# A change to a kernel

A Trainium2 kernel in raw Bass. Each change is traced through the code before it is run; then its result is given, and at the end why.

## The inputs

From the reference program:

~~~python
D_MODEL = 2048
BATCH = 1
SEQ = 256
DEPTH = 2
N_MIXERS = 2
N_GLA_LAYERS = (DEPTH + 1) // 2
N_FOX_LAYERS = DEPTH // 2
GLA_HEADS = 4
GLA_KEY_DIM = D_MODEL // 2
GLA_VAL_DIM = D_MODEL
GLA_HEAD_K = GLA_KEY_DIM // GLA_HEADS
GLA_HEAD_V = GLA_VAL_DIM // GLA_HEADS
GLA_GATE_RANK = 16
GLA_GATE_TEMP = 16.0
GLA_CHUNK = 64
GLA_IN = 2 * GLA_KEY_DIM + 2 * GLA_VAL_DIM + GLA_GATE_RANK
FOX_HEAD_DIM = 128
FOX_HEADS = D_MODEL // FOX_HEAD_DIM
FOX_BLOCK = 128
FOX_IN = 4 * D_MODEL + FOX_HEADS
D_FF = ((8 * D_MODEL + 2) // 3 + 255) // 256 * 256
RMS_EPS = 1e-6
kernel_name = "hybrid_gla_fox_interleaved"
_drawn_inputs = setup_inputs
def setup_inputs(seed: int = 0) -> dict:
    key = jax.random.key(seed)
    ks = jax.random.split(key, 17)
    f32 = jnp.float32
    def nrm(k, shape, scale):
        return jax.random.normal(k, shape, f32) * scale
    D = D_MODEL
    return {
        "x": nrm(ks[0], (BATCH, SEQ, D), 1.0),
        "norm_mix": 1.0 + nrm(ks[1], (DEPTH, D), 0.02),
        "norm_ffn": 1.0 + nrm(ks[2], (DEPTH, D), 0.02),
        "gla_w_in": nrm(ks[3], (N_GLA_LAYERS, D, GLA_IN), D ** -0.5),
        "gla_w_g2": nrm(ks[4], (N_GLA_LAYERS, GLA_GATE_RANK, GLA_KEY_DIM), GLA_GATE_RANK ** -0.5),
        "gla_b_g2": nrm(ks[5], (N_GLA_LAYERS, GLA_KEY_DIM), 0.02),
        "gla_o_gain": 1.0 + nrm(ks[6], (N_GLA_LAYERS, GLA_HEAD_V), 0.02),
        "gla_w_o": nrm(ks[7], (N_GLA_LAYERS, GLA_VAL_DIM, D), GLA_VAL_DIM ** -0.5),
        "fox_w_in": nrm(ks[8], (N_FOX_LAYERS, D, FOX_IN), D ** -0.5),
        "fox_b_f": 1.0 + nrm(ks[9], (N_FOX_LAYERS, FOX_HEADS), 0.1),
        "fox_q_gain": 1.0 + nrm(ks[10], (N_FOX_LAYERS, FOX_HEAD_DIM), 0.02),
        "fox_k_gain": 1.0 + nrm(ks[11], (N_FOX_LAYERS, FOX_HEAD_DIM), 0.02),
        "fox_w_o": nrm(ks[12], (N_FOX_LAYERS, D, D), D ** -0.5),
        "ffn_w_gate": nrm(ks[13], (DEPTH, D, D_FF), D ** -0.5),
        "ffn_w_up": nrm(ks[14], (DEPTH, D, D_FF), D ** -0.5),
        "ffn_w_down": nrm(ks[15], (DEPTH, D_FF, D), D_FF ** -0.5),
    }
def setup_inputs(seed=0):
    import zlib
    import numpy as np
    out = dict(_drawn_inputs(seed))
    spreads = {}
    factors = {'norm_ffn': 3.019,
     'gla_b_g2': 8.0,
     'gla_o_gain': 4.389,
     'fox_b_f': 36.2,
     'fox_q_gain': 32.992,
     'fox_k_gain': 34.592}
    for name, (base, spread) in spreads.items():
        noise = np.random.default_rng([zlib.crc32(name.encode()), seed]).standard_normal(out[name].shape)
        drawn = base * np.exp(spread * noise) if base else spread * noise
        out[name] = __import__('jax').numpy.asarray(drawn.astype(out[name].dtype))
    for name, factor in factors.items():
        out[name] = (out[name] * factor).astype(out[name].dtype)
    return out
~~~

## The kernel

This version passes the check below. Parts that the changes do not touch are left out, as marked.

~~~python
from contextlib import ExitStack
import numpy as np
import concourse.bass as bass
from concourse import mybir
F32 = mybir.dt.float32
F32R = mybir.dt.float32r
U32 = mybir.dt.uint32
ALU = mybir.AluOpType
ACT = mybir.ActivationFunctionType
AX = mybir.AxisListType
P = 128
Q = 32
SLOTS = 4
KC_CHUNK = 2
N = 512
TB = 2
# ... lines 17 to 19 left out
class Lin:
    def __init__(self, base, per=0, reg=None):
        self.base, self.per, self.reg = base, per, reg
    def __add__(self, k):
        return Lin(self.base + k, self.per, self.reg)
    def __mul__(self, k):
        return Lin(self.base * k, self.per * k, self.reg)
    def rounds(self):
        assert self.per % SLOTS == 0
        return Lin(self.base // SLOTS, self.per // SLOTS, self.reg)
    @property
    def v(self):
        return self.base if self.reg is None else self.reg * self.per + self.base
def wait(eng, sem, count):
    if count.reg is not None or count.base > 0:
        eng.wait_ge(sem, count.v)
def build(nc, x, norm_mix, norm_ffn, gla_w_in, gla_w_g2, gla_b_g2, gla_o_gain, gla_w_o,
          fox_w_in, fox_b_f, fox_q_gain, fox_k_gain, fox_w_o, w_gate, w_up, w_down, out):
    S, D = x.shape[1], x.shape[2]
    KC = D // P
    DT = D // N
    CH = KC // KC_CHUNK
    DFF = w_gate.shape[2]
    FT = DFF // N
    HC = DFF // P
    HCH = HC // KC_CHUNK
# ... lines 46 to 49 left out
    GH = D // HV
# ... lines 51 to 53 left out
    QT = KD // N
    assert S == TB * P and HV == N and HD == P and R == FH == 16
    C = {}
    c = 0
    for name, chunks in (("gla_in", (2 * QT + 2 * DT) * CH), ("gla_o", DT * CH), ("ffn0", 2 * FT * CH),
                         ("down0", DT * HCH), ("fox_in", 4 * DT * CH), ("fox_o", DT * CH),
                         ("ffn1", 2 * FT * CH), ("down1", DT * HCH)):
        C[name] = c
        c += chunks
        assert c % SLOTS == 0
    G = {}
    g = 0
    for name, tiles in (("gla_y", GH), ("gla_o", DT), ("ffn0", FT),
# ... lines 67 to 72 stand in the diff
    with ctx:
        def sb(name, shape, dt=F32):
            return ctx.enter_context(nc.sbuf_tensor(name, shape, dt))
        def sem(name):
            return ctx.enter_context(nc.semaphore(name))
# ... lines 78 to 83 stand in the diff
        w_hi = sb("w_hi", [P, SLOTS, KC_CHUNK * N], F32R)
        w_lo = sb("w_lo", [P, SLOTS, KC_CHUNK * N], F32R)
        stage = sb("stage", [P, TB, N])
# ... lines 87 to 92 stand in the diff
        b_f = sb("b_f", [FH, 1])
        ones = sb("ones", [P, R])
        nhalf = sb("nhalf", [P, TB * FH])
        sumsq = sb("sumsq", [P, 4, TB, DT])
        rstd = sb("rstd", [P, 4, TB])
# ... lines 98 to 102 left out
        narrow = sb("narrow", [R, S])
        diag = sb("diag", [P, TB, P])
        ohr = sb("o_rstd", [P, GH, TB])
        grstd = sb("gla_rstd", [P, TB])
        qrstd = sb("gla_q_rstd", [P, TB])
# ... lines 108 to 113 stand in the diff
            return nc.alloc_sbuf_tensor_at(name, shape, dt, offset=base + offset)
        K = 1024
        ht_hi = at("ht_hi", [P, HC, S], 0, F32R)
        ht_lo = at("ht_lo", [P, HC, S], 44 * K, F32R)
        hraw = at("ht_raw", [P, N // P, S], 88 * K)
# ... lines 119 to 142 left out
        ac = at("gla_ac", [P, GH, P], 86 * K)
# ... lines 144 to 157 left out
        acc = ctx.enter_context(nc.psum_tensor("acc", [P, 2, TB, N], F32))
        tp = ctx.enter_context(nc.psum_tensor("tp", [P, 4, S], F32))
        wk = ctx.enter_context(nc.psum_tensor("wk", [P, 2, N], F32))
        wk4 = wk[:, :, :].rearrange("p b (f t) -> p (b f) t", t=S)
        landed = [sem(f"chunk_landed_{s}") for s in range(SLOTS)]
        hi_done, lo_done, chunk_used = sem("hi_done"), sem("lo_done"), sem("chunk_used")
        x_landed = [sem(f"x_landed_{h}") for h in range(CH)]
        half_turned, half_hi, half_lo = sem("x_half_turned"), sem("x_half_hi"), sem("x_half_lo")
        rows_summed, last_stored = sem("last_rows_summed"), sem("last_rows_stored")
# ... lines 167 to 172 left out
        staged, turned, tp_hi, tp_lo = sem("staged"), sem("turned"), sem("tp_hi_read"), sem("tp_lo_read")
# ... lines 174 to 192 left out
        fqk_staged, fqk_turned, k_scaled = sem("fox_qk_staged"), sem("fox_qk_turned"), sem("fox_k_scaled")
        c_ready, c_stored, bias_landed, bias_ready = (sem("minus_c_ready"), sem("minus_c_stored"),
                                                      sem("bias_landed"), sem("bias_ready"))
        qk_mm, prob_done, max_done, prob_turned, pT_done = (sem("logits"), sem("prob_done"), sem("max_done"),
# ... lines 197 to 202 stand in the diff
        @block.sync
        def _(sp):
            def load(src, row, col, c, j):
                slot = j % SLOTS
                wait(sp, lo_done, c + (j - SLOTS + 1))
                sp.dma_start(
                    raw[:, slot, :].rearrange("p (k n) -> p k n", n=N),
                    src[row:row + KC_CHUNK * P, bass.ds(col, N) if not isinstance(col, int) else slice(col, col + N)]
                    .rearrange("(k p) n -> p k n", p=P)).then_inc(landed[slot], 16)
            def project(src, col0, tiles, c0):
                with sp.Fori(0, tiles // 2) as i:
                    for j in range(2 * CH):
                        load(src, j % CH * KC_CHUNK * P, i * (2 * N) + (col0 + j // CH * N),
                             Lin(c0, 2 * CH, i), j)
            def swiglu(layer, c_up, c_down):
                with sp.Fori(0, FT) as i:
# ... lines 219 to 228 stand in the diff
                    .then_inc(x_landed[h], 16)
            x_before = {0: (0,), 1: (1,), 2: (2,), 3: (3,), 4: (4, 5), 5: (6,), 6: (7,)}
            for j in range(2 * CH):
                for h in x_before.get(j, ()):
# ... lines 233 to 241 left out
            for b in range(TB):
                sp.wait_ge(staged, G["ffn1"] + FT + DT + b)
                sp.dma_start(out[0, b * P:(b + 1) * P, (DT - 1) * N:DT * N], stage[:, b, :]).then_inc(last_stored, 16)
            sp.wait_ge(last_stored, 16 * TB)
        @block.tensor
        def _(pe):
            def turn(n, second=ident):
                wait(pe, tp_hi, n)
                wait(pe, tp_lo, n)
                wait(pe, staged, n + 1)
# ... lines 252 to 256 left out
            def tile(pair, c, off, hi, lo, chunks=CH, turn_n=None, mid=None, before=None, ready=None,
                     rows_first=False, second=ident):
                for j in range(chunks):
                    if before is not None:
                        before(j)
                    if ready is not None and j == chunks - 2:
                        pe.wait_ge(tp_hi, ready)
                        pe.wait_ge(tp_lo, ready)
# ... lines 265 to 269 left out
                    if j == 6 and turn_n is not None:
                        wait(pe, tp_hi, turn_n + 1)
                        wait(pe, tp_lo, turn_n + 1)
                    slot = (c.base + off + j) % SLOTS
                    wait(pe, lo_done, c + (off + j + 1))
                    order = [(r, b) for r in range(KC_CHUNK) for b in range(TB)]
                    if rows_first and j == chunks - 1:
                        order = [(r, b) for b in range(TB) for r in range(KC_CHUNK)]
                    for r, b in order:
                        k = j * KC_CHUNK + r
                        wh = w_hi[:, slot, r * N:(r + 1) * N]
                        wl = w_lo[:, slot, r * N:(r + 1) * N]
                        o = acc[:, pair, b, :]
                        xh, xl = hi[:, k, b * P:(b + 1) * P], lo[:, k, b * P:(b + 1) * P]
                        pe.matmul(o, xh, wh, start=(k == 0), stop=False)
                        pe.matmul(o, xh, wl, start=False, stop=False)
                        last = pe.matmul(o, xl, wh, start=False, stop=(k == chunks * KC_CHUNK - 1))
# ... lines 287 to 292 stand in the diff
                for k in range(KC):
                    w = hl[:, k * NW:k * NW + P]
                    pe.matmul(wk[:, 0, 0:S], w, xt_hi[:, k, :], start=(k == 0), stop=False)
                    last = pe.matmul(wk[:, 0, 0:S], w, xt_lo[:, k, :], start=False, stop=(k == KC - 1))
# ... lines 297 to 304 left out
            def out_and_ffn(c_o, g_o, c_up, g_up, c_down, g_down, second):
# ... lines 306 to 308 left out
                tile(0, Lin(c_up), 0, xt_hi, xt_lo, turn_n=Lin(g_up - 1))
                tile(1, Lin(c_up), CH, xt_hi, xt_lo)
                with pe.Fori(1, FT) as i:
                    cc = Lin(c_up, 2 * CH, i)
                    tile(0, cc, 0, xt_hi, xt_lo)
# ... lines 314 to 322 stand in the diff
                    pe.wait_ge(half_lo, h - 1)
                pe.wait_ge(x_landed[h], 16)
                if h == 0:
                    pe.wait_ge(flip_made, 1)
# ... lines 327 to 367 left out
            def level_product(m):
                kind = levels[m]
# ... lines 370 to 479 left out
        def _(ac):
            chain = [0]
            def link(ins):
                ins.then_inc(act_chain, 1)
                chain[0] += 1
                ac.wait_ge(act_chain, chain[0])
            def hi(c, j):
                slot = (c.base + j) % SLOTS
                cj = c + j
                wait(ac, landed[slot], cj.rounds() * 16 + 16)
                wait(ac, chunk_used, cj + (1 - SLOTS))
                nc.scalar.activation(w_hi[:, slot, :], raw[:, slot, :], ACT.Copy).then_inc(hi_done, 1)
            def tile(c, off, empty, turned_tile=None, mid=None, chunks=CH, after_8=None, swapped_tile=None):
                for j in range(3):
                    hi(c, off + j)
                if empty is not None:
                    empty()
                for j in range(3, 7):
                    hi(c, off + j)
                if turned_tile is not None:
                    turned_tile()
                if mid is not None:
                    mid()
                hi(c, off + 7)
                if swapped_tile is not None:
                    swapped_tile()
                if chunks > CH:
                    if after_8 is not None:
                        after_8()
                    long_tail(c, off)
            def long_tail(c, off):
                with ac.Fori(0, 3) as i:
                    for j in range(SLOTS):
# ... lines 513 to 518 stand in the diff
                    ac.wait_ge(staged, n + 1)
                elif t:
                    ac.wait_ge(squared, t)
                for b in range(TB):
                    last = nc.scalar.activation(act[:, b, :], src[:, b, :], ACT.Square,
                                                accum_out=sumsq[:, norm, b, t:t + 1])
                last.then_inc(squared, 1)
            def turn_x(n, gain, t, src=tp):
                ac.wait_ge(turned, n + 1)
                for kk in range(4):
                    k = 4 * t + kk
                    last = nc.scalar.activation(xt_hi[:, k, :], src[:, kk, :], ACT.Copy,
                                                scale=gcol[:, gain + k:gain + k + 1])
                last.then_inc(tp_hi, 1)
            def turn_h(n, t):
                wait(ac, turned, n + 1)
                nc.scalar.activation(ht_hi[:, bass.ds(t.v * 4, 4), :] if t.reg is not None
                                     else ht_hi[:, 4 * t.base:4 * t.base + 4, :],
                                     hraw[:, :, :], ACT.Copy).then_inc(tp_hi, 1)
            def turn_y(n, t, gain):
                ac.wait_ge(turned, n + 1)
                if gain is None:
                    nc.scalar.activation(yt_hi[:, 4 * t:4 * t + 4, :], tp[:, :, :], ACT.Copy).then_inc(tp_hi, 1)
# ... lines 542 to 545 left out
                last.then_inc(tp_hi, 1)
            def scaled(dst, pair, used, scale, func, done, free=None):
                wait(ac, chunk_used, used)
                if free is not None:
                    wait(ac, turned, free)
# ... lines 551 to 554 left out
            def narrow_split(src, hl, which):
                ac.wait_ge(narrow_landed[which], 16)
                nc.scalar.activation(hl[:, :], src[:, :], ACT.Copy).then_inc(narrow_hi, 1)
            def narrow_read(which):
                ac.wait_ge(narrow_mm, which + 1)
                nc.scalar.activation(narrow[:, :], wk[0:R, 0, 0:S], ACT.Copy)
                nc.scalar.activation(narrow_low[:, :], wk[Q:Q + R, 0, 0:S], ACT.Copy).then_inc(narrow_out, 1)
            def out_and_ffn(c_o, g_o, c_up, g_up, c_down, g_down, norm, first, first_turn, after):
                gain = (0, GAIN_FFN0, 0, GAIN_FFN1)[norm]
                for t in range(DT):
                    tile(Lin(c_o), t * CH, first if t == 0 else lambda: squares(g_o + t - 1, norm, t - 1),
# ... lines 566 to 574 stand in the diff
                        last = nc.scalar.activation(act[:, b, :], acc[:, 0, b, :], ACT.Silu,
                                                    scale=rstd[:, norm, b:b + 1])
# ... lines 577 to 596 stand in the diff
                             src.rearrange("(k p) r -> p k r", p=P)).then_inc(narrow_landed[which], 16)
            rows = [(GAIN_MIX0, norm_mix.rearrange("l (k p) -> (l k) p", p=P)),
                    (GAIN_FFN0, norm_ffn.rearrange("l (k p) -> (l k) p", p=P)),
                    (GAIN_O, gla_o_gain[0].rearrange("(k p) -> k p", p=P)),
# ... lines 601 to 632 left out
            c0 = Lin(C["gla_in"])
# ... lines 634 to 809 left out
        def _(ve):
            chain = [0]
            def link(ins):
                ins.then_inc(dve_chain, 1)
                chain[0] += 1
                ve.wait_ge(dve_chain, chain[0])
            def lo(c, j):
                slot = (c.base + j) % SLOTS
                wait(ve, hi_done, c + (j + 1))
                nc.vector.tensor_tensor(w_lo[:, slot, :], raw[:, slot, :], w_hi[:, slot, :].bitcast(F32),
                                        ALU.subtract).then_inc(lo_done, 1)
# ... lines 821 to 844 left out
            def add_x(n, m, pair, used, t, saved):
                ve.wait_ge(chunk_used, used)
                ve.wait_ge(turned, n)
                if m is not None:
                    ve.wait_ge(squared, m)
                if saved:
                    ve.wait_ge(x_saved, saved)
                nc.vector.tensor_tensor(stage[:, :, :], acc[:, pair, :, :], xres[:, :, t * N:(t + 1) * N],
                                        ALU.add).then_inc(staged, 1)
            def turn_x(n, gain, t, src=tp):
                ve.wait_ge(tp_hi, n + 1)
                for kk in range(4):
                    k = 4 * t + kk
                    last = nc.vector.scalar_tensor_tensor(
                        out=xt_lo[:, k, :], in0=src[:, kk, :], scalar=gcol[:, gain + k:gain + k + 1],
                        in1=xt_hi[:, k, :].bitcast(F32), op0=ALU.mult, op1=ALU.subtract)
                last.then_inc(tp_lo, 1)
            QUADS = [(i, j) for i in range(4) for j in range(4)]
            def swap_h(n, first, count):
                if first == 0:
                    wait(ve, staged, n + 1)
                    wait(ve, tp_hi, n)
                    wait(ve, tp_lo, n)
                src = stage[:, :, :].rearrange("p b (k c) -> p b k c", c=P)
                dst = hraw[:, :, :].rearrange("p k (b t) -> p b k t", t=P)
                for i, j in QUADS[first:first + count]:
                    last = nc.vector.transpose(dst[32 * j:32 * j + 32, :, :, 32 * i:32 * i + 32],
                                               src[32 * i:32 * i + 32, :, :, 32 * j:32 * j + 32])
                if first + count == len(QUADS):
                    last.then_inc(turned, 1)
            def turn_h(n, t):
                wait(ve, turned, n + 1)
                wait(ve, tp_hi, n + 1)
# ... lines 878 to 883 stand in the diff
                    nc.vector.tensor_tensor(yt_lo[:, 4 * t:4 * t + 4, :], tp[:, :, :],
                                            yt_hi[:, 4 * t:4 * t + 4, :].bitcast(F32),
                                            ALU.subtract).then_inc(tp_lo, 1)
# ... lines 887 to 892 left out
                last.then_inc(tp_lo, 1)
            def narrow_split(src, hl, which):
                ve.wait_ge(narrow_hi, which + 1)
                w, v = (t[:, 0:KC * NW].rearrange("p (k r) -> p k r", r=NW) for t in (src, hl))
                nc.vector.tensor_tensor(v[:, :, Q:Q + R], w[:, :, 0:R], v[:, :, 0:R].bitcast(F32),
                                        ALU.subtract).then_inc(narrow_lo, 1)
            def sum_narrow(which):
                ve.wait_ge(narrow_out, which + 1)
                nc.vector.tensor_tensor(narrow[:, :], narrow[:, :], narrow_low[:, :],
                                        ALU.add).then_inc(narrow_sum, 1)
                ve.wait_ge(narrow_sum, which + 1)
            def out_and_ffn(c_o, g_o, c_up, g_up, c_down, g_down, m, norm, first, first_turn, saved):
                gain = (0, GAIN_FFN0, 0, GAIN_FFN1)[norm]
                def add_o(t):
                    add_x(g_o + t, m + t if t else None, t % 2, c_o + (t + 1) * CH, t, saved + t)
                def four_swaps(n):
                    return lambda j: swap_h(n, 4 * (j - 3), 4) if 3 <= j < 7 else None
                tile(Lin(c_o), 0, first, first_turn)
                for t in range(1, DT):
                    tile(Lin(c_o), t * CH, lambda: add_o(t - 1), swaps=four_swaps(Lin(g_o + t - 1)),
                         swapped_tile=lambda: turn_x(g_o + t - 1, gain, t - 1, hraw))
                def hidden(i):
                    wait(ve, chunk_used, Lin(c_up + (i.base + 1) * 2 * CH, i.per * 2 * CH, i.reg))
                    wait(ve, gate_done, i + ((norm // 2) * FT + 1))
                    wait(ve, turned, i + g_up)
                    if i.reg is None and i.base == 0:
                        ve.wait_ge(squared, m + DT)
                        ve.wait_ge(x_saved, saved + DT)
                        ve.wait_ge(rstd_ready, norm + 1)
                    for b in range(TB):
                        last = nc.vector.scalar_tensor_tensor(
                            out=stage[:, b, :], in0=acc[:, 1, b, :], scalar=rstd[:, norm, b:b + 1],
                            in1=act[:, b, :], op0=ALU.mult, op1=ALU.mult)
                    last.then_inc(staged, 1)
                tile(Lin(c_up), 0, lambda: add_o(3), lambda: turn_x(g_o + 3, gain, 3))
                tile(Lin(c_up), CH)
                def gate_swaps(n):
                    return lambda j: swap_h(n, 2 * (j - 3), 2) if j >= 3 else None
# ... lines 931 to 955 stand in the diff
            c0 = Lin(C["gla_in"])
            def half_x(h):
                ve.wait_ge(half_hi, h + 1)
                for kk in range(KC_CHUNK):
# ... lines 960 to 965 left out
            def swap_qk(t, first, count):
# ... lines 967 to 969 left out
                src = stage[:, :, :].rearrange("p b (k c) -> p b k c", c=P)
                dst = (qT if t < QT else kT)[:, f:f + 4, :].rearrange("p k (b t) -> p b k t", t=P)
# ... lines 972 to 1149 left out
            for t in range(2, 2 * DT):
                tile(Lin(cf), t * CH, fz_read if t == 3 else None, None, minus_c if t == 4 else None,
                     swaps=head_swaps(t - 2, t - 1))
# ... lines 1153 to 1177 left out
            def stage_fy(g):
# ... lines 1179 to 1187 left out
                last.then_inc(staged, 1)
# ... lines 1189 to 1199 left out
            def after1(t):
                if (t, 2) in jobs:
                    jobs[t, 2]()
            tile(Lin(C_FV), 0, None, None, jobs.get((0, 1)), swaps=head_swaps(6, 7))
# ... lines 1204 to 1211 stand in the diff
                    ve.wait_ge(out_stored, 16 * t)
                nc.vector.tensor_tensor(stage[:, :, :], acc[:, t % 2, :, :], xres[:, :, t * N:(t + 1) * N],
                                        ALU.add).then_inc(staged, 1)
            out_and_ffn(C["fox_o"], G["fox_o"], C["ffn1"], G["ffn1"], C["down1"], None, 12, 3,
                        lambda: after1(2 * DT - 1), lambda: turn_y(fy + 3, 3, None), 8)
            last = slice((DT - 1) * N, DT * N)
            for b in range(TB):
                if b == 0:
                    ve.wait_ge(rows_summed, 1)
                    ve.wait_ge(out_stored, 16 * (DT - 1))
                else:
                    ve.wait_ge(chunk_used, C["down1"] + DT * HCH)
                nc.vector.tensor_tensor(stage[:, b, :], acc[:, (DT - 1) % 2, b, :], xres[:, b, last],
                                        ALU.add).then_inc(staged, 1)
        @block.gpsimd
        def _(po):
            chain = [0]
            def link(ins):
                ins.then_inc(pool_chain, 1)
                chain[0] += 1
                po.wait_ge(pool_chain, chain[0])
# ... lines 1233 to 1338 left out
            for t in range(DT - 1):
                po.wait_ge(staged, G["ffn1"] + FT + t + 1)
# ... lines 1341 to 1343 left out
_INS = ['x', 'norm_mix', 'norm_ffn', 'gla_w_in', 'gla_w_g2', 'gla_b_g2', 'gla_o_gain', 'gla_w_o',
        'fox_w_in', 'fox_b_f', 'fox_q_gain', 'fox_k_gain', 'fox_w_o', 'ffn_w_gate', 'ffn_w_up', 'ffn_w_down']
def kernel(**inputs):
    import numpy as _np
# ... lines 1348 to 1354 stand in the diff
        arrays[f"in_{name}_dram"] = a
        args.append(nc.dram_tensor(f"in_{name}_dram", a.shape, _mybir.dt.from_np(a.dtype), kind="ExternalInput").ap())
    args.append(nc.dram_tensor("out_0_dram", inputs["x"].shape, _mybir.dt.float32, kind="ExternalOutput").ap())
# ... lines 1358 to 1360 left out
~~~

## The check

Each version is built for the chip and then run in the instruction-level simulator with its race detector on. The run must end, and the outputs must be finite and agree with the reference within bounds. A version can fail by a data race, a semaphore race, a deadlock, NaN or inf, wrong values, a read of memory that it has not written, or a refusal by the build. The simulator fills memory that was never written with NaN and refuses most reads of bytes that still belong to an earlier tile.

## Change 1, to the kernel above

~~~diff
--- before.py
+++ after.py
@@ -67,6 +67,17 @@
                         ("down0", DT), ("fox_y", DT), ("fox_o", DT), ("ffn1", FT)):
         G[name] = g
         g += tiles
+    SEVEN = 4
+    ORDER = [("one", 0, j) for j in range(SEVEN, SEVEN + 6)]
+    for j in range(SEVEN):
+        ORDER += [("seven", 0, j), ("seven", 1, j)]
+        if j + 1 < SEVEN:
+            ORDER += [("one", 0, SEVEN + 6 + 4 * j + m) for m in range(4)]
+    ORDER += [("one", 0, j) for j in range(SEVEN + 6 + 4 * (SEVEN - 1), HCH)]
+    ORDER += [("one", 1, j) for j in range(SEVEN, HCH)]
+    assert len(ORDER) == 2 * HCH and SEVEN % 2 == 0
+    SEVENS = [n for n, (kind, t, j) in enumerate(ORDER) if kind == "seven" and t == 0]
+    DONE = SEVENS[-1] + 6
     C_GV = C["gla_in"] + 2 * QT * CH
     C_FV = C["fox_in"] + 2 * DT * CH
     ctx = ExitStack()
@@ -78,6 +89,10 @@
         ALIGN = 2048
         sb("pad", [P, (-(-(-nc.sbuf_base // 32) * 32)) % ALIGN // 4])
         xres = sb("xres", [P, TB, D])
+        s_hi = [sb(f"sum_hi{i}", [P, 2, 4, P], F32R) for i in range(SEVEN // 2)]
+        s_at = [nc.sbuf_base]
+        sb("sum_lo0_room", [P, 1024])
+        xt_at = nc.sbuf_base
         xt_hi = sb("xt_hi", [P, KC, S], F32R)
         xt_lo = sb("xt_lo", [P, KC, S], F32R)
         raw = sb("raw", [P, SLOTS, KC_CHUNK * N])
@@ -87,6 +102,7 @@
         act = sb("act", [P, TB, N])
         ident = sb("ident", [P, P])
         flip = sb("flip", [P, P])
+        s_at.append(nc.sbuf_base)
         masks = sb("masks", [P, len(LEVELS) + 1, P])
         grow = sb("grow", [84, P])
         gcol = sb("gcol", [P, 84])
@@ -108,6 +124,15 @@
         gtot = sb("gla_last_gate", [P, GF, 2])
         base = -(-nc.sbuf_base // 512) * 512
         room = [0]
+        def over(name, shape, address, dt=F32):
+            return nc.alloc_sbuf_tensor_at(name, shape, dt, offset=address)
+        s_raw = [over(f"sum_raw{i}", [P, 2, 4, P], a) for i, a in enumerate(s_at)]
+        s_lo = [over(f"sum_lo{i}", [P, 2, 4, P], a, F32R) for i, a in enumerate(s_at)]
+        xt_half = 4 * KC * S // 2
+        d_hi = over("diff_hi", [P, 4, N], xt_at + xt_half, F32R)
+        d_lo = over("diff_lo", [P, 4, N], xt_at + 3 * xt_half, F32R)
+        d_raw = over("diff_raw", [P, 4, N], xt_at + 3 * xt_half)
+        u_sum = over("product_sums", [P, 4, N], xt_at + 3 * xt_half)
         def at(name, shape, offset, dt=F32):
             size = 4 * int(np.prod(shape[1:]))
             room[0] = max(room[0], offset + size)
@@ -197,6 +222,11 @@
                                                             sem("prob_turned"), sem("prob_T_done"))
         neg_made = sem("causal_mask_made")
         fv_done, og_done, pv_mm, rec_done = sem("fox_v_done"), sem("og_done"), sem("pv_product"), sem("rec_done")
+        sum_raw, sum_hi, sum_lo = sem("sums_made"), sem("sums_high"), sem("sums_low")
+        diff_raw, diff_hi, diff_lo, diff_used = (sem("differences_made"), sem("differences_high"),
+                                                 sem("differences_low"), sem("seven_products"))
+        p1_read, u_made, x_joined = sem("first_product_read"), sem("product_sums_made"), sem("x_joined")
+        seven_acc = [tp[:, 2 * i:2 * i + 2, :].rearrange("p a t -> p (a t)") for i in range(2)]             + [wk[:, i, :] for i in range(2)]
         block = ctx.enter_context(nc.Block())
         GAIN_MIX0, GAIN_MIX1, GAIN_FFN0, GAIN_FFN1, GAIN_O, BIAS_G, GAIN_QK = 0, 16, 32, 48, 64, 68, 76
         ROW_LOADS = 5
@@ -219,10 +249,9 @@
                     for j in range(2 * CH):
                         load((w_gate, w_up)[j // CH][layer], j % CH * KC_CHUNK * P, i * N,
                              Lin(c_up, 2 * CH, i), j)
-                with sp.Fori(0, DT // 2) as i:
-                    for j in range(2 * HCH):
-                        load(w_down[layer], j % HCH * KC_CHUNK * P, i * (2 * N) + j // HCH * N,
-                             Lin(c_down, 2 * HCH, i), j)
+                for i in range(DT // 2):
+                    for n, (kind, t, j) in enumerate(ORDER):
+                        load(w_down[layer], j * KC_CHUNK * P, i * (2 * N) + t * N, Lin(c_down + 2 * HCH * i), n)
             def load_x(h):
                 s = slice(h * KC_CHUNK * P, (h + 1) * KC_CHUNK * P)
                 sp.dma_start(xres[:, :, s], x[0, :, s].rearrange("(b p) n -> p b n", p=P)) \
@@ -287,6 +316,62 @@
                         if rows_first and j == chunks - 1 and (r, b) == (KC_CHUNK - 1, 0):
                             last.then_inc(rows_summed, 1)
                     last.then_inc(chunk_used, 1)
+            def three(o, xh, xl, wh, wl, start, stop):
+                pe.matmul(o, xh, wh, start=start, stop=False)
+                pe.matmul(o, xh, wl, start=False, stop=False)
+                return pe.matmul(o, xl, wh, start=False, stop=stop)
+            def seven_products(c, n, j, step, first, last):
+                a, b = (c + n) % SLOTS, (c + n + 1) % SLOTS
+                i, jj = j // 2, j % 2
+                k = KC_CHUNK * j
+                block0, block1 = slice(0, P), slice(P, S)
+                upper, lower = slice(0, N), slice(N, 2 * N)
+                pe.wait_ge(lo_done, c + n + 2)
+                if first:
+                    pe.wait_ge(sum_lo, SEVEN // 2 * (step // (DT // 2 * SEVEN) + 1))
+                three(seven_acc[0], ht_hi[:, k, block0], ht_lo[:, k, block0], w_hi[:, a, upper], w_lo[:, a, upper],
+                      first, last)
+                three(acc[:, 0, 0, :], ht_hi[:, k + 1, block0], ht_lo[:, k + 1, block0], w_hi[:, a, lower],
+                      w_lo[:, a, lower], False, last).then_inc(chunk_used, 1)
+                three(acc[:, 1, 0, :], s_hi[i][:, jj, 3, :], s_lo[i][:, jj, 3, :], w_hi[:, b, lower],
+                      w_lo[:, b, lower], first, False).then_inc(chunk_used, 1)
+                pe.wait_ge(diff_lo, step + 1)
+                three(seven_acc[1], s_hi[i][:, jj, 0, :], s_lo[i][:, jj, 0, :], d_hi[:, 0, :], d_lo[:, 0, :],
+                      first, last)
+                three(seven_acc[3], s_hi[i][:, jj, 2, :], s_lo[i][:, jj, 2, :], d_hi[:, 1, :], d_lo[:, 1, :],
+                      first, last)
+                three(seven_acc[2], s_hi[i][:, jj, 1, :], s_lo[i][:, jj, 1, :], d_hi[:, 2, :], d_lo[:, 2, :],
+                      first, last)
+                three(acc[:, 0, 1, :], ht_hi[:, k + 1, block1], ht_lo[:, k + 1, block1], d_hi[:, 3, :],
+                      d_lo[:, 3, :], False, last).then_inc(diff_used, 1)
+            def down(c, layer, ready):
+                for pp in range(DT // 2):
+                    c0 = c + pp * 2 * HCH
+                    for n, (kind, t, j) in enumerate(ORDER):
+                        if kind == "seven":
+                            if t == 0:
+                                seven_products(c0, n, j, (layer * (DT // 2) + pp) * SEVEN + j, j == 0,
+                                               j == SEVEN - 1)
+                            continue
+                        if pp == 0 and t == 0 and j == HCH - 2:
+                            pe.wait_ge(tp_hi, ready)
+                            pe.wait_ge(tp_lo, ready)
+                        slot = (c0 + n) % SLOTS
+                        pe.wait_ge(lo_done, c0 + n + 1)
+                        ends = t == 1 and j == HCH - 1
+                        final = ends and layer == 1 and pp == DT // 2 - 1
+                        order = [(r, b) for r in range(KC_CHUNK) for b in range(TB)]
+                        if final:
+                            order = [(r, b) for b in range(TB) for r in range(KC_CHUNK)]
+                        for r, b in order:
+                            k = KC_CHUNK * j + r
+                            rows, cols = slice(b * P, (b + 1) * P), slice(r * N, (r + 1) * N)
+                            begins = r == 0 and (n == 0 or (t == 1 and b == 1 and j == SEVEN))
+                            last = three(acc[:, t, b, :], ht_hi[:, k, rows], ht_lo[:, k, rows], w_hi[:, slot, cols],
+                                         w_lo[:, slot, cols], begins, ends and r == KC_CHUNK - 1)
+                            if final and (r, b) == (KC_CHUNK - 1, 0):
+                                last.then_inc(rows_summed, 1)
+                        last.then_inc(chunk_used, 1)
             def narrow_product(hl, which):
                 pe.wait_ge(narrow_lo, which + 1)
                 pe.wait_ge(gains_ready, 2)
@@ -314,9 +399,7 @@
                     tile(1, cc, CH, xt_hi, xt_lo)
                 pe.wait_ge(tp_hi, g_up + FT - 1)
                 pe.wait_ge(tp_lo, g_up + FT - 1)
-                for t in range(DT):
-                    tile(t % 2, Lin(c_down), t * HCH, ht_hi, ht_lo, HCH,
-                         ready=g_up + FT if t == 0 else None, rows_first=g_down is None and t == DT - 1)
+                down(c_down, int(g_down is None), g_up + FT)
             def half_turn(h):
                 if h >= 2:
                     pe.wait_ge(half_hi, h - 1)
@@ -513,6 +596,31 @@
                         hi(Lin(c.base + off + 8, SLOTS, i), j)
                 for j in range(20, HCH):
                     hi(c, off + j)
+            def sums_hi(i):
+                ac.wait_ge(sum_raw, i + 1)
+                nc.scalar.activation(s_hi[i % (SEVEN // 2)][:, :, :, :], s_raw[i % (SEVEN // 2)][:, :, :, :],
+                                     ACT.Copy).then_inc(sum_hi, 1)
+            def read_p1(g):
+                ac.wait_ge(diff_used, (g + 1) * SEVEN)
+                nc.scalar.activation(u_sum[:, 0, :], seven_acc[0], ACT.Copy).then_inc(p1_read, 1)
+            def diff_high(step):
+                ac.wait_ge(diff_raw, step + 1)
+                nc.scalar.activation(d_hi[:, :, :], d_raw[:, :, :], ACT.Copy).then_inc(diff_hi, 1)
+            def down(c, layer, events):
+                for pp in range(DT // 2):
+                    c0 = c + pp * 2 * HCH
+                    for n, (kind, t, j) in enumerate(ORDER):
+                        if (kind, t) == ("seven", 1):
+                            slot = (c0 + n) % SLOTS
+                            ac.wait_ge(landed[slot], (c0 + n) // SLOTS * 16 + 16)
+                            ac.wait_ge(chunk_used, c0 + n + 1 - SLOTS)
+                            nc.scalar.activation(w_hi[:, slot, N:2 * N], raw[:, slot, N:2 * N],
+                                                 ACT.Copy).then_inc(hi_done, 1)
+                            diff_high((layer * (DT // 2) + pp) * SEVEN + j)
+                        else:
+                            hi(Lin(c0), n)
+                        if (pp, n) in events:
+                            events[pp, n]()
             def squares(n, norm, t):
                 src = stage[:, :, :] if n is not None else xres[:, :, t * N:(t + 1) * N]
                 if n is not None:
@@ -566,9 +674,10 @@
                          first_turn if t == 0 else None,
                          swapped_tile=(lambda: turn_x(g_o + t - 1, gain, t - 1, hraw)) if t else None)
                 def silu(i):
-                    used = Lin(c_up + CH, 2 * CH, i) if i is not None else Lin(c_up + CH)
-                    wait(ac, chunk_used, used)
-                    wait(ac, staged, Lin(g_up, 1, i) if i is not None else Lin(g_up))
+                    count = i if isinstance(i, int) else 0
+                    reg = i is not None and not isinstance(i, int)
+                    wait(ac, chunk_used, Lin(c_up + CH, 2 * CH, i) if reg else Lin(c_up + (2 * count + 1) * CH))
+                    wait(ac, staged, Lin(g_up, 1, i) if reg else Lin(g_up + count))
                     if i is None:
                         ac.wait_ge(rstd_ready, norm + 1)
                     for b in range(TB):
@@ -577,20 +686,25 @@
                     last.then_inc(gate_done, 1)
                 tile(Lin(c_up), 0, lambda: squares(g_o + 3, norm, 3), lambda: turn_x(g_o + 3, gain, 3))
                 tile(Lin(c_up), CH, lambda: silu(None))
-                with ac.Fori(1, FT) as i:
+                layer = int(g_down is None)
+                for i in range(1, 1 + SEVEN // 2):
+                    cc = Lin(c_up + i * 2 * CH)
+                    tile(cc, 0, None)
+                    tile(cc, CH, lambda: silu(i), lambda: turn_h(Lin(g_up - 1 + i), Lin(i - 1)))
+                    sums_hi(layer * (SEVEN // 2) + i - 1)
+                with ac.Fori(1 + SEVEN // 2, FT) as i:
                     cc = Lin(c_up, 2 * CH, i)
                     tile(cc, 0, None)
                     tile(cc, CH, lambda: silu(i), lambda: turn_h(Lin(g_up - 1, 1, i), Lin(-1, 1, i)))
-                for t in range(DT):
-                    if g_down is None and t:
-                        tile(Lin(c_down), t * HCH, None, chunks=HCH)
-                    elif t == 0:
-                        tile(Lin(c_down), 0, None, chunks=HCH,
-                             after_8=lambda: turn_h(Lin(g_up + FT - 1), Lin(FT - 1)))
-                    else:
-                        tile(Lin(c_down), t * HCH, lambda: squares(g_down + t - 1, after, t - 1), chunks=HCH,
-                             swapped_tile=lambda: turn_x(g_down + t - 1, (GAIN_MIX0, 0, GAIN_MIX1, 0)[after], t - 1,
-                                                         hraw))
+                events = {(0, 10): lambda: turn_h(Lin(g_up + FT - 1), Lin(FT - 1))}
+                for pp in range(DT // 2):
+                    events[pp, DONE] = lambda pp=pp: read_p1(layer * (DT // 2) + pp)
+                if not layer:
+                    gain = GAIN_MIX1
+                    for t, pp, n in ((0, 0, DONE + 6), (1, 1, 4), (2, 1, DONE + 6)):
+                        events[pp, n] = lambda t=t: squares(g_down + t, after, t)
+                        events[pp, n + 6] = lambda t=t: turn_x(g_down + t, GAIN_MIX1, t, hraw)
+                down(c_down, layer, events)
             def load_narrow(dst, src, which):
                 ac.wait_ge(pad_made, 1 + which)
                 ac.dma_start(dst[:, 0:KC * NW].rearrange("p (k r) -> p k r", r=NW)[:, :, 0:R],
@@ -878,6 +992,75 @@
                 s = bass.ds(t.v * 4, 4) if t.reg is not None else slice(4 * t.base, 4 * t.base + 4)
                 nc.vector.tensor_tensor(ht_lo[:, s, :], hraw[:, :, :], ht_hi[:, s, :].bitcast(F32),
                                         ALU.subtract).then_inc(tp_lo, 1)
+            def sums(i):
+                src = hraw[:, :, :].rearrange("p (j r) (b t) -> p j r b t", r=KC_CHUNK, t=P)
+                a11, a12, a21, a22 = (src[:, :, r, b, :] for b in range(TB) for r in range(KC_CHUNK))
+                dst = s_raw[i % (SEVEN // 2)]
+                if i >= SEVEN // 2:
+                    ve.wait_ge(diff_used, i // (SEVEN // 2) * (DT // 2) * SEVEN)
+                nc.vector.tensor_tensor(dst[:, :, 2, :], a11, a21, ALU.subtract)
+                link(nc.vector.tensor_tensor(dst[:, :, 0, :], a21, a22, ALU.add))
+                link(nc.vector.tensor_tensor(dst[:, :, 1, :], dst[:, :, 0, :], a11, ALU.subtract))
+                nc.vector.tensor_tensor(dst[:, :, 3, :], a12, dst[:, :, 1, :], ALU.subtract).then_inc(sum_raw, 1)
+            def sums_lo(i):
+                ve.wait_ge(sum_raw, i + 1)
+                ve.wait_ge(sum_hi, i + 1)
+                ii = i % (SEVEN // 2)
+                nc.vector.tensor_tensor(s_lo[ii][:, :, :, :], s_raw[ii][:, :, :, :], s_hi[ii][:, :, :, :].bitcast(F32),
+                                        ALU.subtract).then_inc(sum_lo, 1)
+            def differences(c, n, step):
+                a, b = (c + n) % SLOTS, (c + n + 1) % SLOTS
+                assert b == a + 1
+                ve.wait_ge(landed[a], (c + n) // SLOTS * 16 + 16)
+                ve.wait_ge(landed[b], (c + n + 1) // SLOTS * 16 + 16)
+                if step:
+                    ve.wait_ge(diff_used, step)
+                two = raw[:, b, :].rearrange("p (r n) -> p r n", n=N)
+                link(nc.vector.tensor_tensor(d_raw[:, 0:2, :], two, raw[:, a:b + 1, 0:N], ALU.subtract))
+                link(nc.vector.tensor_tensor(d_raw[:, 2, :], raw[:, b, N:2 * N], d_raw[:, 0, :], ALU.subtract))
+                nc.vector.tensor_tensor(d_raw[:, 3, :], raw[:, a, N:2 * N], d_raw[:, 2, :],
+                                        ALU.subtract).then_inc(diff_raw, 1)
+            def join(g, t, part):
+                p1, p5, p6, p7 = seven_acc
+                x = [[xres[:, b, (t + i) * N:(t + i + 1) * N] for b in range(TB)] for i in range(2)]
+                u = [u_sum[:, i, :] for i in range(4)]
+                if part == 0:
+                    ve.wait_ge(p1_read, g + 1)
+                    nc.vector.tensor_tensor(x[0][0], x[0][0], u[0], ALU.add).then_inc(x_joined, 1)
+                    nc.vector.tensor_tensor(u[0], p6, u[0], ALU.add).then_inc(u_made, 1)
+                elif part == 1:
+                    ve.wait_ge(u_made, 4 * g + 1)
+                    nc.vector.tensor_tensor(u[1], p7, u[0], ALU.add).then_inc(u_made, 1)
+                    nc.vector.tensor_tensor(u[2], p5, u[0], ALU.add).then_inc(u_made, 1)
+                elif part == 2:
+                    ve.wait_ge(u_made, 4 * g + 3)
+                    nc.vector.tensor_tensor(u[3], p5, u[1], ALU.add).then_inc(u_made, 1)
+                    nc.vector.tensor_tensor(x[0][1], x[0][1], u[1], ALU.add).then_inc(x_joined, 1)
+                else:
+                    ve.wait_ge(u_made, 4 * g + 4)
+                    nc.vector.tensor_tensor(x[1][0], x[1][0], u[2], ALU.add).then_inc(x_joined, 1)
+                    nc.vector.tensor_tensor(x[1][1], x[1][1], u[3], ALU.add).then_inc(x_joined, 1)
+                    ve.wait_ge(x_joined, 4 * g + 4)
+            def down(c, layer, events):
+                for pp in range(DT // 2):
+                    c0 = c + pp * 2 * HCH
+                    for n, (kind, t, j) in enumerate(ORDER):
+                        step = (layer * (DT // 2) + pp) * SEVEN + j
+                        if (kind, t) == ("seven", 0):
+                            differences(c0, n, step)
+                        if (kind, t) == ("seven", 1):
+                            slot = (c0 + n) % SLOTS
+                            ve.wait_ge(hi_done, c0 + n + 1)
+                            nc.vector.tensor_tensor(w_lo[:, slot, N:2 * N], raw[:, slot, N:2 * N],
+                                                    w_hi[:, slot, N:2 * N].bitcast(F32),
+                                                    ALU.subtract).then_inc(lo_done, 1)
+                            ve.wait_ge(diff_hi, step + 1)
+                            nc.vector.tensor_tensor(d_lo[:, :, :], d_raw[:, :, :], d_hi[:, :, :].bitcast(F32),
+                                                    ALU.subtract).then_inc(diff_lo, 1)
+                        else:
+                            lo(Lin(c0), n)
+                        if (pp, n) in events:
+                            events[pp, n]()
             def turn_y(n, t, gain):
                 ve.wait_ge(tp_hi, n + 1)
                 if gain is None:
@@ -931,25 +1114,42 @@
                 def up_swaps(n):
                     return lambda j: swap_h(n, 10 + 2 * j, 2) if j < 3 else None
                 tile(Lin(c_up), 2 * CH, lambda: hidden(Lin(0)), swaps=gate_swaps(Lin(g_up)))
-                tile(Lin(c_up), 3 * CH, None, lambda: turn_h(Lin(g_up), Lin(0)), swaps=up_swaps(Lin(g_up)))
-                with ve.Fori(2, FT) as i:
+                layer = norm // 2
+                def turn_sums(n, i):
+                    sums(layer * (SEVEN // 2) + i)
+                    turn_h(n, Lin(i))
+                tile(Lin(c_up), 3 * CH, None, lambda: turn_sums(Lin(g_up), 0), swaps=up_swaps(Lin(g_up)))
+                for i in range(2, 1 + SEVEN // 2):
+                    sums_lo(layer * (SEVEN // 2) + i - 2)
+                    n = Lin(g_up - 1 + i)
+                    tile(Lin(c_up + i * 2 * CH), 0, lambda: hidden(Lin(i - 1)), swaps=gate_swaps(n))
+                    tile(Lin(c_up + i * 2 * CH), CH, None, lambda: turn_sums(n, i - 1), swaps=up_swaps(n))
+                sums_lo(layer * (SEVEN // 2) + SEVEN // 2 - 1)
+                with ve.Fori(1 + SEVEN // 2, FT) as i:
                     cc = Lin(c_up, 2 * CH, i)
                     n = Lin(g_up - 1, 1, i)
                     tile(cc, 0, lambda: hidden(Lin(-1, 1, i)), swaps=gate_swaps(n))
                     tile(cc, CH, None, lambda: turn_h(n, Lin(-1, 1, i)), swaps=up_swaps(n))
-                for t in range(DT):
-                    if t == 0:
-                        n = Lin(g_up + FT - 1)
-                        tile(Lin(c_down), 0, lambda: hidden(Lin(FT - 1)), chunks=HCH, swaps=four_swaps(n),
-                             after_8=lambda: turn_h(n, Lin(FT - 1)))
-                    elif g_down is None:
-                        tile(Lin(c_down), t * HCH, lambda: last_x(t - 1), chunks=HCH)
-                    else:
-                        tile(Lin(c_down), t * HCH,
-                             lambda: add_x(g_down + t - 1, m + DT + t - 1 if t > 1 else None, (t - 1) % 2,
-                                           c_down + t * HCH, t - 1, saved + DT + t - 1),
-                             chunks=HCH, swaps=four_swaps(Lin(g_down + t - 1)),
-                             swapped_tile=lambda: turn_x(g_down + t - 1, GAIN_MIX1, t - 1, hraw))
+                events = {}
+                def swapped(n, pp, at):
+                    for i, where in enumerate(at):
+                        events[pp, where] = lambda i=i: swap_h(Lin(n), 4 * i, 4)
+                events[0, 2] = lambda: hidden(Lin(FT - 1))
+                swapped(g_up + FT - 1, 0, (3, 4, 5, 8))
+                events[0, 11] = lambda: turn_h(Lin(g_up + FT - 1), Lin(FT - 1))
+                for pp in range(DT // 2):
+                    for part in range(4):
+                        events[pp, DONE + part] = lambda pp=pp, part=part: join(layer * (DT // 2) + pp, 2 * pp, part)
+                for t, pp, n in ((0, 0, DONE + 4), (1, 1, 2), (2, 1, DONE + 4)):
+                    used = c_down + (t + 1) * HCH if t % 2 else c_down + (t // 2) * 2 * HCH + SEVENS[-1] + 2
+                    if layer:
+                        events[pp, n] = lambda t=t, used=used: last_x(t, used)
+                        continue
+                    events[pp, n] = lambda t=t, used=used: add_x(g_down + t, m + DT + t if t else None, t % 2, used, t,
+                                                                 saved + DT + t)
+                    swapped(g_down + t, pp, (3, 4, 5, 8) if t % 2 else range(n + 1, n + 5))
+                    events[pp, n + 9] = lambda t=t: turn_x(g_down + t, GAIN_MIX1, t, hraw)
+                down(c_down, layer, events)
             ve.wait_ge(rows_turned, 1)
             nc.vector.tensor_copy(gcol[:, 0:GAIN_FFN0], wk[:, 0, 0:GAIN_FFN0]).then_inc(gains_ready, 1)
             ve.wait_ge(gains_ready, 1)
@@ -1204,8 +1404,8 @@
             for t in range(1, 2 * DT):
                 tile(Lin(C_FV), t * CH, lambda: after1(t - 1), None, jobs.get((t, 1)),
                      swaps=head_swaps(7, None) if t == 1 else None)
-            def last_x(t):
-                ve.wait_ge(chunk_used, C["down1"] + (t + 1) * HCH)
+            def last_x(t, used):
+                ve.wait_ge(chunk_used, used)
                 if t == 0:
                     ve.wait_ge(turned, G["ffn1"] + FT)
                 else:
@@ -1348,7 +1548,8 @@
     import concourse.bacc as _bacc
     from concourse import mybir as _mybir
     from concourse.bass_utils import run_bass_kernel_spmd as _run
-    nc = _bacc.Bacc("TRN2", target_bir_lowering=False, num_devices=1)
+    nc = _bacc.Bacc("TRN2", target_bir_lowering=False, num_devices=1,
+                    dynamic_dma_scratch_size=2048)
     arrays, args = {}, []
     for name in _INS:
         a = _np.ascontiguousarray(inputs[name])
~~~

### Trace

1. The diff, hunk by hunk.
 - `SEVEN`, `ORDER`, `SEVENS`, `DONE`: the chunk order of a pair of down tiles.
 - `s_hi`, `sum_lo0_room`: new SBUF, 3 x 4096 B per partition.
 - `s_at[1]`: an address at `masks`.
 - `over`: `s_raw`/`s_lo` on those addresses; `d_hi` on the upper half of `xt_hi`; `d_lo`, `d_raw`, `u_sum` on the upper half of `xt_lo`.
 - Ten semaphores, and `seven_acc` on the two `tp` banks and the two `wk` banks.
 - SP: down loads unrolled in `ORDER`.
 - PE: `seven_products`, `down`.
 - ACT: `sums_hi`, `read_p1`, `diff_high`, `down`, `silu`, unrolled trips 1 and 2.
 - DVE: `sums`, `sums_lo`, `differences`, `join`, `down`, events, `last_x`.
 - Build: `dynamic_dma_scratch_size=2048`.

2. Order. KC=16, DT=4, CH=8, DFF=5632, so FT=11 and HCH=22. Positions: 0-5 one/0 j=4..9; 6,7 seven j=0; 8-11 j=10..13; 12,13 seven; 14-17 j=14..17; 18,19 seven; 20-23 j=18..21; 24,25 seven; 26-43 one/1 j=4..21. That is 44. SEVENS=[6,12,18,24], DONE=30. Slots (a,b) are (2,3),(0,1),(2,3),(0,1), because c0 is a multiple of 4, so `assert b == a + 1` holds.

3. Algebra. `sums` gives slot 0 = a21+a22 (S1), 1 = S1-a11 (S2), 2 = a11-a21 (S3), 3 = a12-S2 (S4). raw[a] holds B11,B21 and raw[b] holds B12,B22. `differences` gives d0=B12-B11 (T1), d1=B22-B12 (T3), d2=B22-T1 (T2), d3=B21-T2 (-T4). The products are P1 in tp bank 0, P5 in tp bank 1, P6 in wk 0, P7 in wk 1. acc[0,0] += a12·B21, acc[1,0] += S4·B22, acc[0,1] += a22·d3. `join` gives x00+P1; u0=P1+P6; u1=u0+P7 to x[0][1]; u2=u0+P5 to x[1][0]; u3=u1+P5 to x[1][1]. These are Winograd's four results, with signs right.

4. Start flags. acc[0,0] and acc[0,1] start at n==0. acc[1,0] starts at seven j=0 (`first`), acc[1,1] at `t == 1 and b == 1 and j == SEVEN`, n=26. The `seven_acc` banks start at j=0. Each bank holds one group, so no start flag clears another group's bits.

5. Old accumulator readers. Is acc[1,0] overwritten at n=6 before `hidden(FT-1)` reads it? DVE issues hidden after lo(2), and PE waits `lo_done, c + n + 2` = c+8, which comes from a later DVE instruction. Closed. In pair 1, n=0 needs lo_done c0+1, after add_x(0) at (0,34); n=6 follows add_x(1) at (1,2). Closed.

6. Is acc[0,1] finished when add_x(0) waits only chunk_used c+26? The final acc[0,1] matmul increments diff_used after both chunk_used increments, so that wait alone is short. But `join` part 0 at event 30 waits `p1_read`, and ACT raised it after `diff_used, (g + 1) * SEVEN`. That covers it. `last_x` has the same joins before it.

7. Weights. Is raw[a] reloaded before `differences` reads it? w_hi[b] has only its `lower` half written, and PE reads only `lower` of b.

8. Difference buffers. First d_raw write (n=6) against PE's last xt reads: hidden(10) waits chunk_used c_up+176 = c_down, so those reads are over. Later writes wait `diff_used, step`. d_hi is written after diff_raw, and d_lo lies elementwise over d_raw after diff_hi. u_sum is written after diff_used (g+1)·4. DVE waits u_made and x_joined before the next d_raw.

9. turn_x inside down. xt_half is 8192 B, k=8 onward. t=0,1 write k 0-7, outside d. t=2 writes k 8-11 at ACT (1,42) and DVE (1,43), after read_p1 at 30 and the joins 30-33. ACT had seen diff_used 8. Closed.

10. Event cycles. ACT read_p1 at 30 needs PE n=25, fed by hi/lo 25. DVE join at 30 needs that. add_x at 34, squares at 36, swaps 35-38, ACT turn 42, DVE turn 43. For t=1: 2, 4, swaps 3/4/5/8, then 10, 11. For the hidden tile: 2, swaps 3/4/5/8, ACT 10, DVE 11, and PE waits at j=20, n=22. Every wait points backward.

11. Counts. u_made rises 1+2+1=4 and x_joined 1+1+2=4 per g. Steps run 0-15. `sums` in layer 1 waits diff_used 8. PE's sum_lo target is 2·(step//8+1), that is 2 or 4. The `silu` counts (2i+1)·8 and g_up+i match the register form.

12. `sums` reads `hraw` before `turn_h` waits `turned`. Is that a same-engine read after write without a wait? The Trainium skill says the DRAIN does not make such a read safe, while an intervening DVE op or a semaphore does. The last transpose goes with j=2 (`up_swaps`), and the turned hook lies later in the tile, with lo(3) onward between, so the chip's stale window is closed. For explicit ordering, ACT runs turned_tile, which waits `turned`, before hi(off+7). If the DVE hook follows lo(7), hi_done carries that wait across. The DVE `tile` body is left out, so this stays a possible race only.

13. After `down`, tp is reused by PE's `turn`, which waits `staged, n + 1`, raised by DVE after the joins. wk is reused by the next narrow product, which needs fully turned x. Closed. `xres` columns in join: hidden waited x_saved saved+DT, and pair 1 touches columns 2 and 3 while saves of 0 and 1 run.

14. `s_raw[1]` covers 4096 B from `masks`, eight [P,128] planes. With seven levels that is exactly `masks`; fewer would reach `grow` and `gcol`. `LEVELS` and any fox use of masks are left out. Nothing printed reads masks after GLA.

15. Space. 12288 B are added and the scratch shrinks from 16 KiB to 2 KiB, freeing 14336 B, so the total does not grow. Pool's DMA code is mostly left out; the skill warns of too many descriptors for the carveout, but nothing printed shows an excess.

16. Operands. PE writes fp32 PSUM, one bank each. `join` instructions take at most one PSUM input each. ACT reads PSUM and writes SBUF. All are legal.

17. Weighing. No printed line gives a certain fault. The riskiest new access is the hraw read in `sums`, ordered by the intervening lo work and probably by hi_done after ACT's wait on `turned`. The second is the masks overlay. A pass is the likelier forecast, with a data race as the main alternative.

Verdict before the run: it passes the check (chance of passing: 69 in 100).

### Result

The version failed with a data race.

~~~text
RaceCondition: Single-core race (core 0)
READ(ht_raw_59) without proper synchronization with prior op WRITE(ht_raw_59) which is DVE instruction #428, but this READ is only synchronized with DVE instructions through #427.
Prior Instruction I-12055 : DVE StreamTranspose out=[dt.float32@ht_raw_59_set+65632:[[1024, 32], [128, 2], [256, 4], [1, 32]]] in=[dt.float32@stage_set+98368:[[1024, 32], [128, 8], [1, 32]]] 
Current Instruction I-12065 : DVE TensorTensor out=[dt.float32@sum_raw0_49_set+256:[[1024, 128], [512, 2], [1, 128]]] in=[dt.float32@ht_raw_59_set:[[1024, 128], [512, 2], [1, 128]], dt.float32@ht_raw_59_set+128:[[1024, 128], [512, 2], [1, 128]]] op=AluOpType.subtract 
~~~

## Trying a fix

Step 12 found this read and left it as possible. Its first `sums` subtraction reads `ht_raw_59` from offset 0, partitions 64-95 included. DVE #428, the transpose of `QUADS[14]` (65632 = 64*1024 + 96), is unordered; order stops at #427. Intervening `lo` work supplies no completion wait, so `turn_sums` needs its own wait on `turned`.

~~~diff
--- before.py
+++ after.py
@@ -1117,4 +1117,5 @@
                 layer = norm // 2
                 def turn_sums(n, i):
+                    wait(ve, turned, n + 1)
                     sums(layer * (SEVEN // 2) + i)
                     turn_h(n, Lin(i))
~~~

`turned` rises with the last transpose, `QUADS[15]`, after #428, so a wait for `n + 1` covers every quadrant before `sums` reads. All four unrolled uses pass through `turn_sums`. The count is the one `turn_h` already waits for, raised earlier on DVE, so no cycle or space is added. The remaining risk is a fault the first one hid: the `masks` overlay in the fox part, the smaller DMA scratch, or a reused PSUM bank. Chance of passing: 77 in 100.

The patched version passed the check.

The pass confirms that one wait on `turned` ahead of `sums` removes the race; the patched version was not run on a chip. It cures the fault: the wait covers every transpose before the read, and in the four calls through `turn_sums` the same wait inside `turn_h` is now redundant. It gives up only the freedom to issue `sums` before the last transpose completes. No part of the change is lost, and the printed lines show no second place to mend.

## Why change 1 failed

The rule is the checker's: a DVE read of bytes that an earlier DVE instruction wrote needs a semaphore path to that write or an explicit drain between the two, not just queue order. Before the change `turn_h` was the hook itself, so its wait came before any DVE read of a hidden tile in `hraw`.

Harm on a chip is unclear. The Trainium skill says DRAIN does not make such a read safe, but one intervening DVE instruction removed the staleness measured. Intervening `lo` work is likely here.

The trace in hindsight. Step 12 found the right pair and then let it go. It called the stale window closed by intervening `lo` work, and step 17 leaned on that and on "probably by hi_done after ACT's wait on `turned`". Two things were assumed: that a staleness measurement on a chip would satisfy a checker that wants a semaphore path or an explicit drain, and that the hook follows lo(7).

The printed code pointed the other way. `sums` waits on nothing for its source, while `turn_h`, next in `turn_sums`, waits for `turned` first. ACT waits for `turned` only after `hi(c, off + j)` for j up to 6, so no `hi_done` up to that point carries the final transposes. No printed line ordered the read. Step 17 did rank it as the riskiest access, yet still forecast a pass.

The masks overlay of step 14 is also in the patched version, and it passed there.

To carry over. When a new same-engine reader of a buffer is placed ahead of the routine that holds the wait for its producer, find a semaphore path, or an explicit drain, that reaches the new read itself. Intervening compute instructions on that queue count as neither for this race detector.
